# A change to a kernel

A Trainium2 kernel in raw Bass. Each change is traced through the code before it is run; then its result is given, and at the end why.

## The inputs

From the reference program:

~~~python
D_MODEL = 1024
BATCH = 1
SEQ = 256
DEPTH = 2
DEC_BATCH = 8
DEC_SEQ = 8
PAST_LEN = 2048
PAGE_SIZE = 128
SSD_HEAD_DIM = 64
SSD_WIDTH = D_MODEL
SSD_HEADS = SSD_WIDTH // SSD_HEAD_DIM
SSD_GROUPS = 2
SSD_STATE = 128
CONV_WIDTH = 4
CONV_DIM = SSD_WIDTH + 2 * SSD_GROUPS * SSD_STATE
SSD_CHUNK = 128
RET_HEADS = 4
RET_WIDTH = D_MODEL
RET_V_DIM = RET_WIDTH // RET_HEADS
RET_QK_DIM = RET_V_DIM // 2
RET_CHUNK = 128
ROPE_BASE = 10000.0
MIX_WIDTH = SSD_WIDTH + RET_WIDTH
IN_SIZES = (SSD_WIDTH, CONV_DIM, SSD_HEADS, RET_HEADS * RET_QK_DIM, RET_HEADS * RET_QK_DIM, RET_WIDTH, RET_WIDTH)
IN_DIM = SSD_WIDTH + CONV_DIM + SSD_HEADS + 2 * RET_HEADS * RET_QK_DIM + 2 * RET_WIDTH
N_MEM = 256
XA_HEADS = 4
XA_HEAD_DIM = D_MODEL // XA_HEADS
N_EGROUPS = 4
EXPERTS_PER_GROUP = 4
N_EXPERTS = N_EGROUPS * EXPERTS_PER_GROUP
TOP_K = 2
EXPERT_FF = D_MODEL // 2
RMS_EPS = 1e-6
kernel_name = 'hymba_ssd_retention_hmoe_decode_step'
~~~

The reference program's inputs, by name, type and shape:

~~~text
x_prompt: float32 [1, 256, 1024]
x_sample: float32 [8, 8, 1024]
mem_prompt: float32 [1, 256, 1024]
state_ssm: float32 [2, 8, 16, 64, 128]
state_conv: float32 [2, 8, 3, 1536]
state_ret: float32 [2, 8, 4, 128, 256]
cache_mem_k: float32 [2, 8, 256, 4, 256]
cache_mem_v: float32 [2, 8, 256, 4, 256]
norm_mix: float32 [2, 1024]
w_in: float32 [2, 1024, 5648]
conv_w: float32 [2, 4, 1536]
conv_b: float32 [2, 1536]
dt_bias: float32 [2, 16]
a_log: float32 [2, 16]
d_skip: float32 [2, 16]
ssd_gain: float32 [2, 1024]
ret_gain: float32 [2, 1024]
w_out: float32 [2, 2048, 1024]
norm_mem: float32 [2, 1024]
w_mq: float32 [2, 1024, 1024]
w_mk: float32 [2, 1024, 1024]
w_mv: float32 [2, 1024, 1024]
w_mo: float32 [2, 1024, 1024]
norm_ffn: float32 [2, 1024]
w_rg: float32 [2, 1024, 4]
b_rg: float32 [2, 4]
w_re: float32 [2, 1024, 16]
b_re: float32 [2, 16]
w_gate: float32 [2, 16, 1024, 512]
w_up: float32 [2, 16, 1024, 512]
w_down: float32 [2, 16, 512, 1024]
norm_final: float32 [1024]
~~~

## The kernel

This version passes the check below. Parts that the changes do not touch are left out, as marked.

~~~python
from contextlib import ExitStack
import numpy as np
import concourse.bass as bass
from concourse import mybir
F32 = mybir.dt.float32
ACT = mybir.ActivationFunctionType
ALU = mybir.AluOpType
AX = mybir.AxisListType
P = 128
DEPTH = 2
D = 1024
KD = D // P
# ... lines 13 to 15 left out
T = SEQ + NS
PAST = 2048
H, HD, G, N = 16, 64, 2, 128
CW = 4
CC = 12
RH, DK, DV = 4, 128, 256
M = 256
# ... lines 23 to 31 left out
BANK = 512
TOK0 = [0, 128, 256]
TOKN = [128, 128, 64]
SLAB = KD * P
QUAD = 4 * SLAB
# ... lines 37 to 43 left out
Q_MO = 34
Q_MOE = 36
QUADS = Q_MOE + 3 * E
GB = DB // 4
# ... lines 48 to 53 stand in the diff
assert Q_MOE % RING == 0 and (QUADS - Q_MOE) % WIDER == 0
LATER = (QUADS - Q_MOE) // WIDER
def slot_of(q):
    return q % RING if q < Q_MOE else (q - Q_MOE) % WIDER
# ... lines 58 to 63 left out
def layout_of(sizes):
    at, n = {}, 0
    for name, size in sizes:
        at[name] = n
        n += size
    return at, n
CONSTS = [("ident", P), ("ones", P), ("half", P), ("eps", 1),
# ... lines 71 to 81 left out
def constants():
# ... lines 83 to 86 left out
    put("ones", np.ones((P, P)))
    put("half", np.full((P, P), 0.5))
    half = DK // 2
# ... lines 90 to 107 left out
    start = np.ones(T)
# ... lines 109 to 111 left out
    put("eps", np.full((P, 1), EPS))
# ... lines 113 to 115 left out
def build(nc, stream, params, consts, x_in, mem_in, y_out, st_out, conv_out, mk_out, mv_out):
    with ExitStack() as ctx:
        def sb(name, *shape):
            return ctx.enter_context(nc.sbuf_tensor(name, [P, *shape], F32))
        def sem(name):
            return ctx.enter_context(nc.semaphore(name))
        ring = sb("ring", RING, QUAD)
        cst = sb("cst", CN)
        par = sb("par", DEPTH, PN)
# ... lines 125 to 127 left out
        work = sb("work", work_n)
        states_out = sb("states_out", 2, 2048)
# ... lines 130 to 133 left out
        mem = sb("mem", KD, M)
        k_mem = sb("k_mem", KD, M)
        head_tok = sb("head_tok", 10, H)
        dt_tok, acum_tok, last_tok = head_tok[:, 0:4, :], head_tok[:, 4:8, :], head_tok[:, 8:10, :]
        cbm = sb("cbm", G, P)
# ... lines 139 to 145 left out
        spilt = ctx.enter_context(nc.sbuf_tensor("spilt", [P, DEPTH], mybir.dt.int32))
        psum = ctx.enter_context(nc.psum_tensor("psum", [P, 8, BANK], F32))
        def view(tensor, at, *shape):
            n = int(np.prod(shape))
            v = tensor[:, at:at + n]
# ... lines 151 to 166 left out
        b_tok = view(work, 19268, 3, G * N)
        k_tok = view(work, 20036, 3, RH * DK)
        rot_tmp = view(work, 20036, 2, T)
        rstd6 = view(work, 13124, 6, T)
        x_gained = view(work, 3072, KD, T)
        hflat = h[:].rearrange("p a b -> p (a b)")
        x_last = hflat[:, 0:D]
        b_last = hflat[:, D:D + G * N]
        q_dec_s = hflat[:, 1280:1536].rearrange("p (h t) -> p h t", h=RH)
# ... lines 176 to 181 stand in the diff
        k_of = [k_tok[:, t, :] for t in range(3)] + [k_last]
        rows = work[:, 6144:6656]
        wide = view(work, 5376, 3, GB * P)
        vt_mem = view(work, 16196, KD, M)
        v_mem = view(work, 0, 2, D)
        q_all = view(work, 2048, KD, T)
        prob = view(work, 4608, XT, XH, M)
# ... lines 189 to 211 left out
        sflat = states_out[:].rearrange("p a b -> p (a b)")
# ... lines 213 to 232 left out
        def k_(name, n, rows_=P, at=0):
            return cst[0:rows_, CAT[name] + at:CAT[name] + at + n]
        ident, ones = k_("ident", P), k_("ones", P)
# ... lines 236 to 272 left out
        s_oout = sem("s_oout")
# ... lines 274 to 279 left out
        s_offtok = sem("s_offtok")
        s_offt = sem("s_offt")
        s_offadd = sem("s_offadd")
        s_otok = sem("s_otok")
# ... lines 284 to 290 stand in the diff
        s_sum6 = sem("s_sum6")
        s_rstd6 = sem("s_rstd6")
        s_mix = sem("s_mix")
        s_wout = sem("s_wout")
        s_xadd = sem("s_xadd")
        s_mem = sem("s_mem")
        s_mkv = sem("s_mkv")
        s_mkvout = sem("s_mkvout")
# ... lines 299 to 364 left out
        def sum_bank(L, k):
            return 0 if k == 1 or L == DEPTH else 7
# ... lines 367 to 374 left out
        def rows_of(t):
            if t < 2:
                return [(slice(0, P), cols(t))]
# ... lines 378 to 383 stand in the diff
            hb = BANK // LN[t]
            return hb, H // hb
        def batches(a):
            return a.rearrange("p (b n) -> p b n", b=4)
        @block.sync
        def _(sp):
            sp.dma_start(cst[:, 0:FIRST], consts[:, 0:FIRST]).then_inc(s_const, 16)
            sp.dma_start(x[:], x_in).then_inc(s_const, 16)
            sp.dma_start(par[:], params.rearrange("l p n -> p l n")).then_inc(s_const, 16)
            for L in range(DEPTH):
                for q in range(QUADS):
                    s, n = slot_of(q), use_of(L, q)
# ... lines 396 to 403 stand in the diff
                    sp.dma_start(slots[s], stream[L * QUADS + q]).then_inc(loaded[s], 16)
                    if L == 0 and q == RING - 1:
                        sp.dma_start(cst[:, FIRST:], consts[:, FIRST:]).then_inc(s_tables, 16)
                        sp.dma_start(mem[:], mem_in).then_inc(s_mem, 16)
                sp.wait_ge(s_spilt, L + 1)
                with sp.If(sp.value_load(spilt[P - 1:P, L:L + 1], min_val=0, max_val=1) > 0):
                    for e in range(E):
                        sp.wait_ge(d_start, L * (E + 1) + e + 1)
                        q = L * QUADS + Q_MOE + 6 * (e // 2)
                        for m in range(6):
                            sp.dma_start(all_w[:, m // 2, (m % 2) * 2048:(m % 2 + 1) * 2048]
# ... lines 415 to 417 left out
                with sp.Else():
                    sp.sem_inc(d_loaded, 96 * E)
        @block.tensor
        def _(pe):
# ... lines 422 to 429 left out
            def sums_of_squares(L, k):
                done = (L * NNORM + k) * KD
                if k == 0:
                    for j in range(KD):
                        pe.wait_ge(s_sq, done + j + 1)
                        mm = pe.matmul(psum[:, sum_bank(L, k), 0:T], ones, h[:, j, :], start=(j == 0), stop=(j == KD - 1))
                else:
                    pe.wait_ge(s_acc, (L * 2 + k) * (KD - 2))
                    pe.matmul(psum[:, sum_bank(L, k), 0:T], ones, rstd[:], start=True, stop=False)
                    pe.wait_ge(s_sq, done + KD)
                    mm = pe.matmul(psum[:, sum_bank(L, k), 0:T], ones, squares[:, 1, :], start=False, stop=True)
                mm.then_inc(s_sum, 1)
            def products(out, w, base, step, rhs, gained=None):
                for j in range(KD):
                    if gained is not None:
                        pe.wait_ge(s_gain, gained * KD + j + 1)
                    a = base + j * step
                    mm = pe.matmul(out, w[:, a:a + P], rhs[:, j, :], start=(j == 0), stop=(j == KD - 1))
                    if j == 0:
                        first(mm)
                return mm
# ... lines 451 to 454 left out
            def turned_rows(out, src, t):
                if t < 2:
                    return pe.transpose(out, src[:, cols(t)], ident)
                for j in range(4):
                    own = TILE0[t] + j * DS
                    mm = pe.matmul(out[32 * j:32 * j + DS, :], src[:, own:own + DS], ident, start=True, stop=True,
                                   skip_group_check=True)
                return mm
            def mixer(L):
# ... lines 464 to 469 left out
                def project(q0, chunks, banks=4, src=h, gained=None):
                    nonlocal n_proj
                    for c in chunks:
# ... lines 473 to 475 left out
                        products(psum[:, n_proj % banks, 0:T], w, (c % 4) * SLAB, P, src, gained).then_inc(s_proj, 1)
# ... lines 477 to 499 left out
                def turn(group, t):
# ... lines 501 to 504 left out
                    for i, src in enumerate(group):
                        mm = turned_rows(psum[:, b, i * P:(i + 1) * P], src, t)
# ... lines 507 to 525 left out
                for t in range(4):
                    for i, src in enumerate((dt_row, acum_row)):
                        pe.transpose(psum[:, b, (4 * i + t) * H:(4 * i + t + 1) * H],
                                     src[0:H, cols(t)] if t < 2 else wide[0:H, i, (t - 2) * P:(t - 1) * P],
# ... lines 530 to 535 left out
                def scores_cb(t):
                    for u in ((t,) if t < 2 else (2, 3)):
                        for g in range(G):
                            at = g * P + (u - t) * LG
                            for r, c in rows_of(u):
                                mm = pe.matmul(psum[r, 4, at:at + LN[u]], xbc[:, 8 + g, c], xbc[:, 10 + g, cols(u)],
                                               start=True, stop=True)
                    mm.then_inc(s_cb, 1)
                def broadcast(step):
# ... lines 545 to 549 left out
                    pe.matmul(psum[:, (5, 7)[step % 2], 0:BANK], ones[0:H, :], rows[0:H, :], start=True, stop=True)\
# ... lines 551 to 553 left out
                evacuated(n_proj - 1)
                n_mem = 0
                def project_memory(chunks):
                    nonlocal n_mem
# ... lines 558 to 567 stand in the diff
                def chunk_states(t):
                    pe.wait_ge(s_xdec, L * 4 + t + 1)
                    for g in range(G):
                        mm = pe.matmul(psum[:, 2 + g, 0:BANK], b_tok[:, t, g * N:(g + 1) * N],
                                       x_tok[:, t, g * BANK:(g + 1) * BANK], start=True, stop=True)
                    mm.then_inc(s_cs, 1)
                def retention_scores(t):
                    for u in ((t,) if t < 2 else (2, 3)):
                        n = LN[u]
                        for r in range(RH):
                            at = (u - t) * RH * n + r * n
                            for s, c in rows_of(u):
                                mm = pe.matmul(psum[s, 5, at:at + n], kq[:, r, c], kq[:, RH + r, cols(u)],
                                               start=True, stop=True)
                    mm.then_inc(s_score, 1)
                def turn_late(i):
# ... lines 584 to 586 left out
                    else:
                        for g in range(G):
# ... lines 589 to 592 left out
                for step in range(10):
# ... lines 594 to 622 left out
                    for hh in range(hb):
# ... lines 624 to 628 left out
                        if t == 1:
                            mm = pe.matmul(o, states_out[:, 0, hd * HD:(hd + 1) * HD],
# ... lines 631 to 633 left out
                for t in range(3):
# ... lines 635 to 638 left out
                    else:
                        pe.wait_ge(s_oout, L * 3 + t)
# ... lines 641 to 660 left out
                    else:
                        for gb in range(GB):
                            for r in range(RH):
                                for e in range(2):
                                    c = 2 * r + e
                                    at = (gb * RH + r) * LG
                                    mm = pe.matmul(psum[:, 7, c * NS + gb * LG:c * NS + (gb + 1) * LG],
                                                   v_of[2 + gb][:, r * DV + e * P:r * DV + (e + 1) * P],
                                                   decays[:, 0, at:at + LG], start=True, stop=True)
                        mm.then_inc(s_o, 1)
                def from_states(k):
# ... lines 672 to 677 left out
                    for i in range(RH if ret else G):
                        width = DV if ret else BANK
                        src = q_dec_s[:, i, :] if ret else xbc[:, 10 + i, tok(2)]
                        for j in range(4):
                            own = gb * LG + j * DS
                            a = j * 1024 + i * width
                            mm = pe.matmul(psum[32 * j:32 * j + DS, 5 + i * width // BANK,
                                                i * width % BANK:i * width % BANK + width],
                                           src[:, own:own + DS], w[:, a:a + width], start=True, stop=True,
# ... lines 687 to 727 left out
                    if k == 0:
                        project_memory(1)
                project_memory(1)
# ... lines 731 to 737 stand in the diff
                mm.then_inc(s_sum6, 1)
# ... lines 739 to 745 stand in the diff
                project_memory(16 - n_mem)
                pe.wait_ge(s_mkvout, (L + 1) * 16)
                def turn_values(i):
# ... lines 749 to 757 left out
                for j in range(KD):
# ... lines 759 to 761 left out
                    for i in range(2 * KD):
                        if j == 0 and i % KD == 0:
                            pe.wait_ge(s_mix, L * 2 + i // KD + 1)
                        a = (j % 2) * 2 * SLAB + i * P
                        src = xbc[:, i, :] if i < KD else kq[:, i - KD, :]
                        mm = pe.matmul(psum[:, j % 4, 0:T], w[:, a:a + P], src, start=(i == 0), stop=(i == 15))
# ... lines 768 to 774 left out
            def attention(L):
                pe.wait_ge(s_vtout, (L + 1) * 4)
                def queries(hp):
                    for c in range(4 * hp, 4 * hp + 4):
# ... lines 779 to 781 left out
                        products(psum[:, 4 + c % 4, 0:T], w, (c % 4) * SLAB, P, h,
# ... lines 783 to 786 left out
                def scores(hp):
                    pe.wait_ge(s_qout, L * KD + 4 * hp + 4)
                    for t in range(2):
                        if hp == 1:
                            pe.wait_ge(s_xexp, L * 8 + t + 1)
                        for rr in range(2):
                            for c in range(2):
                                k = 2 * (2 * hp + rr) + c
                                mm = pe.matmul(psum[:, t, rr * M:(rr + 1) * M], q_all[:, k, tok(t)], k_mem[:, k, :],
# ... lines 796 to 799 left out
                    for gb in range(GB):
# ... lines 801 to 804 left out
                        for rr in range(2):
                            for c in range(2):
                                k = 2 * (2 * hp + rr) + c
                                for b in range(4):
                                    own = SEQ + (4 * gb + b) * DS
                                    a = ((b * 2 + rr) * 2 + c) * M
                                    mm = pe.matmul(psum[32 * b:32 * b + DS, 2 + gb, rr * M:(rr + 1) * M],
                                                   q_all[:, k, own:own + DS], w[:, a:a + M],
# ... lines 813 to 878 left out
                for c in range(KD):
# ... lines 880 to 882 left out
                    products(psum[:, c % 4, 0:T], w, (c % 4) * SLAB, P, h).then_inc(s_wout, 1)
                    if c % 4 == 3:
                        free(Q_MO + c // 4)
            def moe(L):
                def turn_h(i):
# ... lines 888 to 890 left out
                    for c in range(4):
                        out, src = psum[rows_in(t, half), i % 5, c * P:(c + 1) * P], x_routed[:, 4 * half + c, tok(t)]
# ... lines 893 to 1048 left out
                if L == DEPTH - 1:
                    sums_of_squares(L + 1, 0)
            def dense(L):
# ... lines 1052 to 1056 left out
                with pe.Fori(0, E) as e:
                    pe.wait_ge(d_orow, L * E + e + 1)
                    pe.matmul(psum[:, 6, 0:T], ones[0:E, :], one_row[0:E, 0, :], start=True, stop=True)\
# ... lines 1060 to 1077 left out
            for L in range(DEPTH):
# ... lines 1079 to 1082 left out
        def _(act):
            def square(L, k, j):
                if k == 0:
                    dst = h[:, j, :]
                else:
                    dst = squares[:, j % 2, :]
                    if j >= 2:
                        act.wait_ge(s_acc, (L * 2 + k - 1) * (KD - 2) + max(1, j - 2))
                act.activation(dst, x[:, j, :], ACT.Square, scale=D ** -0.5).then_inc(s_sq, 1)
                if j == KD - 2:
                    warm()
            def warm():
                act.activation(table[0:1, 0:1], k_("eps", 1, 1), ACT.Ln)
            def inverse_rms(L, k):
                act.wait_ge(s_sum, L * NNORM + k + 1)
                act.activation(rstd[:], psum[:, sum_bank(L, k), 0:T], ACT.Ln, bias=k_("eps", 1))
                act.drain()
                act.activation(rstd[:], rstd[:], ACT.Exp, scale=-0.5).then_inc(s_rstd, 1)
            def mixer(L):
# ... lines 1102 to 1107 left out
                def memory(chunks):
                    nonlocal n_mem
                    for _ in range(chunks):
# ... lines 1111 to 1118 stand in the diff
                    nonlocal n_evac
                    act.wait_ge(s_proj, L * 45 + n_evac + 1)
                    act.activation(dst, psum[0:rows_, n_evac % banks, 0:T], func).then_inc(s_evac, 1)
                    n_evac += 1
                def turned(dst, width):
                    nonlocal nt
                    if nt < 12 or nt % 2 == 0:
                        act.wait_ge(s_t, L * 22 + nt + 1)
                        act.activation(dst, psum[:, 4 + nt % 4, 0:width], ACT.Copy).then_inc(s_tout[nt % 2], 1)
                    nt += 1
                for c in range(CC):
                    act.wait_ge(s_proj, L * 45 + n_evac + 1)
                    b = n_evac % 4
                    act.activation(raw[:, c, CW - 1:XS0], psum[:, b, 0:SEQ], ACT.Copy)
                    act.activation(raw[:, c, XS0:XW].rearrange("p (b j) -> p b j", b=DB)[:, :, CW - 1:],
                                   psum[:, b, SEQ:T].rearrange("p (b j) -> p b j", b=DB), ACT.Copy)\
# ... lines 1135 to 1141 left out
                act.activation(dt_tmp[0:H, 4, :], dt_tmp[0:H, 3, :], ACT.Ln)
# ... lines 1143 to 1164 left out
                for t in range(3):
                    turned(b_of[t], G * N)
                act.wait_ge(s_t, L * 22 + nt + 1)
                b = 4 + nt % 4
                act.activation(head_tok[:], psum[:, b, 0:10 * H].rearrange("p (t h) -> p t h", t=10), ACT.Copy)\
# ... lines 1170 to 1172 left out
                def late(i):
                    act.wait_ge(s_late, L * 3 + i + 1)
                    dst, src = ((x_last[:, 0:BANK], psum[:, 2, :]), (x_last[:, BANK:], psum[:, 3, :]),
                                (b_last, psum[:, 1, 0:G * N]))[i]
                    act.activation(dst, src, ACT.Copy).then_inc(s_lateout, 1)
                for step in range(10):
# ... lines 1179 to 1196 left out
                    if step == 4:
                        act.wait_ge(s_cs, L * 2 + 1)
                        act.activation(states_out[:, 0, 0:1024].rearrange("p (a b) -> p a b", a=2),
                                       psum[:, 2:4, :], ACT.Copy).then_inc(s_csout, 1)
# ... lines 1201 to 1206 left out
                    elif t == 3:
# ... lines 1208 to 1211 left out
                for t in range(3):
                    memory(1)
                    act.wait_ge(s_o, L * 3 + t + 1)
                    if t < 2:
                        act.activation(kq[:, :, tok(t)].rearrange("p (a b) t -> p a b t", a=2),
                                       psum[:, 2:4, :].rearrange("p a (b t) -> p a b t", b=4), ACT.Copy)\
                            .then_inc(s_oout, 1)
                    else:
                        act.activation(kq[:, :, tok(2)], psum[:, 7, :].rearrange("p (c t) -> p c t", c=KD), ACT.Copy)\
                            .then_inc(s_oout, 1)
                    if t == 0:
                        act.wait_ge(s_kv, L * 2 + 1)
                        act.activation(states_out[:, 0, 1024:2048].rearrange("p (a b) -> p a b", a=2),
                                       psum[:, 0:2, :], ACT.Copy).then_inc(s_kvout, 1)
                def off_to_tok(k):
                    act.wait_ge(s_off, L * 4 + k + 1)
                    act.activation(off_tok.rearrange("p (a n) -> p a n", a=2), psum[:, 5:7, :], ACT.Copy)\
# ... lines 1229 to 1239 left out
                act.wait_ge(s_gated, L * 2 + 2)
                act.activation(h[:, :, tok(2)], xbc[:, 0:KD, tok(2)], ACT.Square, scale=DV ** -0.5).then_inc(s_sq6, 1)
                memory(1)
# ... lines 1243 to 1256 stand in the diff
                for j in range(KD):
                    if 2 <= j < 6:
                        i = j - 2
                        act.wait_ge(s_vt, L * 4 + i + 1)
                        act.activation(v_mem[:, i // 2, (i % 2) * BANK:(i % 2 + 1) * BANK], psum[:, 4 + i % 2, :],
                                       ACT.Copy).then_inc(s_vtout, 1)
# ... lines 1263 to 1265 left out
            def attention(L):
                def exps(hp):
                    for i in range(XT):
                        u = 4 * hp + i
                        act.wait_ge(s_xmax, L * 8 + u + 1)
                        for rr in range(2):
                            act.activation(prob[:, i, 2 * hp + rr, :], psum[:, i, rr * M:(rr + 1) * M], ACT.Exp,
                                           bias=xmax[:, u, rr:rr + 1], scale=1.0 / 16,
                                           accum_out=xsum[:, u, rr:rr + 1])
                        act.drain().then_inc(s_xexp, 1)
                def prompt_out(hp):
                    for j in range(4 * hp, 4 * hp + 4):
                        act.wait_ge(s_xo, L * KD + j + 1)
                        act.activation(h[:, j, 0:SEQ], psum[:, 4 + j % 4, 0:SEQ], ACT.Copy).then_inc(s_xoout, 1)
                def sample_out(hp):
                    for gb in range(GB):
                        act.wait_ge(s_xos, L * 4 + 2 * hp + gb + 1)
                        act.activation(o_tok[:, gb, hp * BANK:(hp + 1) * BANK], psum[:, 2 * hp + gb, :], ACT.Copy)\
# ... lines 1284 to 1294 left out
            def moe(L):
                act.wait_ge(s_rtok, L + 1)
                act.activation(rstd_tok, psum[:, 5, 0:3], ACT.Copy)
                act.drain()
                for i in range(6):
# ... lines 1300 to 1302 left out
                    act.activation(h_tok[r, t, half * BANK:(half + 1) * BANK],
                                   psum[r, i % 5, :], ACT.Copy, scale=rstd_tok[r, t:t + 1])\
# ... lines 1305 to 1308 left out
                def packed(p, half):
# ... lines 1310 to 1313 left out
                    act.activation(h_packed[:, p % 2, 4 * half:4 * half + 4, :],
                                   psum[:, 4 + half, :].rearrange("p (j c) -> p j c", j=4), ACT.Copy)\
# ... lines 1316 to 1318 left out
                for p in range(PAIRS):
# ... lines 1320 to 1329 left out
                    act.activation(y_pair[:, 0:BANK], psum[:, 2, :], ACT.Copy).then_inc(s_y0, 1)
                act.wait_ge(s_spilt, L + 1)
                with act.If(act.value_load(spilt[P - 1:P, L:L + 1], min_val=0, max_val=1) > 0):
                    act.wait_ge(d_gt, L + 1)
                    act.activation(gate_row[0:E, :], psum[0:E, 5, 0:T], ACT.Copy).then_inc(d_grow, 1)
                    for e in range(E):
                        act.wait_ge(d_gb, L * E + e + 1)
                        act.activation(all_gates[:, e, :], psum[:, 6, 0:T], ACT.Copy).then_inc(d_gbout, 1)
# ... lines 1338 to 1355 left out
        def _(dve):
# ... lines 1357 to 1363 left out
            def gained(L, gain, dst, j):
                a = PAT[gain] + j
                dve.tensor_scalar(dst[:, j, :], x[:, j, :], par[:, L, a:a + 1], None, ALU.mult).then_inc(s_gain, 1)
            def add_to_x(L, k):
                for j in range(KD):
                    dve.wait_ge(s_wout, (L * 2 + k - 1) * KD + j + 1)
                    dve.tensor_tensor(x[:, j, :], x[:, j, :], psum[:, j % 4, 0:T], ALU.add).then_inc(s_xadd, 1)
                    if j >= 2:
# ... lines 1372 to 1374 left out
                        dve.tensor_tensor(rstd[:], so_far, squares[:, (j - 1) % 2, :], ALU.add).then_inc(s_acc, 1)
# ... lines 1376 to 1381 left out
            def mixer(L):
# ... lines 1383 to 1397 left out
                for j in range(2 * RH):
# ... lines 1399 to 1403 left out
                    dve.tensor_tensor(kq[:, j, :], own, k_("cos", T), ALU.mult).then_inc(s_vout, 1)
                    dve.drain()
                    dve.tensor_tensor(kq[:, j, :], kq[:, j, :], tmp, ALU.add).then_inc(s_rotated, 1)
# ... lines 1407 to 1474 left out
                for i in range(12, 21):
                    if i % 2 == 1:
                        dst, t, at, width = outs[i - 12]
# ... lines 1478 to 1529 left out
                for step in range(10):
# ... lines 1531 to 1553 left out
                    g0 = i * hb * G // H
# ... lines 1555 to 1557 left out
                    else:
                        e = e.rearrange("p (g h) l -> p g h l", g=G)
                        dve.tensor_tensor(e, e, cbm[:, :, (t - 2) * LG:(t - 1) * LG].unsqueeze(2)
                                          .broadcast_to([P, G, H // G, LG]), ALU.mult)
# ... lines 1562 to 1567 left out
                    if step == KD:
                        dve.wait_ge(s_cs, L * 2 + 2)
                        st = states_out[:, 0, 0:1024].rearrange("p (a b) -> p a b", a=2)
                        dve.tensor_tensor(st, st, psum[:, 2:4, :], ALU.add).then_inc(s_csout, 1)
# ... lines 1572 to 1583 left out
                    if t == 1:
                        st = states_out[:, 0, 0:1024].rearrange("p (h d) -> p h d", h=H)
# ... lines 1586 to 1588 left out
                for t in range(3):
                    dve.wait_ge(s_score, L * 3 + t + 1)
                    if t < 2:
                        dve.tensor_tensor(decays[:, 0, :], psum[:, 5, :], k_("decay", RH * P), ALU.mult)
                        if t == 1:
                            dve.tensor_tensor(decays[:, 1, :].rearrange("p (h l) -> p h l", h=RH),
                                              kq[:, RH:2 * RH, tok(t)],
                                              k_("qdecay", RH * P).rearrange("p (h l) -> p h l", h=RH), ALU.mult)
                    else:
                        dve.tensor_tensor(decays[:, 0, 0:RH * NS].rearrange("p (b n) -> p b n", b=GB),
                                          psum[:, 5, 0:RH * NS].rearrange("p (b n) -> p b n", b=GB),
                                          k_("decay_s", RH * LG).unsqueeze(1).broadcast_to([P, GB, RH * LG]), ALU.mult)
                        dve.tensor_tensor(q_dec_s.rearrange("p h (b j) -> p h b j", b=DB),
                                          kq[:, RH:2 * RH, tok(2)].rearrange("p h (b j) -> p h b j", b=DB),
                                          k_("qdecay_s", RH * DS).rearrange("p (h j) -> p h j", h=RH).unsqueeze(2)
                                          .broadcast_to([P, RH, DB, DS]), ALU.mult)
                    for u in ((t,) if t < 2 else (2, 3)):
                        kt = k_of[u].rearrange("p (h d) -> p h d", h=RH)
                        dve.tensor_tensor(kt, kt, k_("kend" if t < 2 else "kend_s", RH).unsqueeze(2)
                                          .broadcast_to([P, RH, DK]), ALU.mult)
                    dve.drain().then_inc(s_decayed, 1)
                    if t == 1:
                        dve.wait_ge(s_kv, L * 2 + 2)
                        for r in range(RH):
                            st = states_out[:, 0, 1024 + r * DV:1024 + (r + 1) * DV]
                            dve.scalar_tensor_tensor(out=st, in0=st, scalar=float(gam[r] ** P),
                                                     in1=psum[:, r // 2, (r % 2) * DV:(r % 2 + 1) * DV],
                                                     op0=ALU.mult, op1=ALU.add)
                        dve.drain().then_inc(s_kvout, 1)
# ... lines 1618 to 1627 stand in the diff
                        dve.wait_ge(s_batch, L * 8 + u + 1)
                        for i in range(2):
                            r = 2 * half + i
                            dve.scalar_tensor_tensor(out=so[:, :, i * DV:(i + 1) * DV],
                                                     in0=ws[:, :, r * DV:(r + 1) * DV], scalar=float(gam[r] ** DS),
                                                     in1=psum[:, 0:4, i * DV:(i + 1) * DV],
                                                     op0=ALU.mult, op1=ALU.add)
                    else:
                        h0 = half * H // G
                        dve.tensor_tensor(so.rearrange("p b (h d) -> p b h d", d=HD),
                                          ws[:, :, half * BANK:(half + 1) * BANK]
                                          .rearrange("p b (h d) -> p b h d", d=HD),
                                          last_s[:, h0:h0 + H // G, 4 * gb:4 * gb + 4].rearrange("p h b -> p b h")
                                          .unsqueeze(3).broadcast_to([P, 4, H // G, HD]), ALU.mult)
                        dve.wait_ge(s_batch, L * 8 + u + 1)
                        dve.drain()
                        dve.tensor_tensor(so, so, psum[:, 0:4, :], ALU.add)
                    dve.drain().then_inc(s_newst, 1)
                def add_off(k):
                    ret, gb = STATES[k]
                    own = slice(SEQ + gb * LG, SEQ + (gb + 1) * LG)
                    dst = (kq[:, :, own] if ret else xbc[:, 0:KD, own]).rearrange("p c (b j) -> p c b j", b=4)
                    dve.wait_ge(s_offt, L * 4 + k + 1)
                    for a in range(2):
                        d = dst[:, 4 * a:4 * a + 4]
                        ins = dve.tensor_tensor(d, d, psum[:, 5 + a, :].rearrange("p (c b j) -> p c b j", c=4, b=4)
                                                [:, :, :, 0:DS], ALU.add)
                    ins.then_inc(s_offadd, 1)
                dve.wait_ge(s_oout, (L + 1) * 3)
                for k in range(4):
                    ret, gb = STATES[k]
                    quad(dve, L, Q_STATE[k])
                    if not ret:
                        dve.wait_ge(s_off, L * 4 + k + 1)
                        dve.tensor_tensor(off_tok.rearrange("p (g h d) -> p g h d", g=G, h=H // G),
                                          psum[:, 5:7, :].rearrange("p g (h d) -> p g h d", h=H // G),
                                          grown[:, gb, :].rearrange("p (g h) -> p g h", g=G).unsqueeze(3)
                                          .broadcast_to([P, G, H // G, HD]), ALU.mult).then_inc(s_offtok, 1)
                    state_half(k, 0)
                    add_off(k)
                    if k == 3:
# ... lines 1669 to 1682 stand in the diff
                dve.wait_ge(s_rstd6, L * 2 + 1)
                for c in range(KD):
                    a = PAT["ssd_gain"] + c
                    ins = dve.scalar_tensor_tensor(out=xbc[:, c, :], in0=xbc[:, c, :], scalar=par[:, L, a:a + 1],
                                                   in1=rstd6[:, c // 4, :], op0=ALU.mult, op1=ALU.mult)
                ins.then_inc(s_mix, 1)
                dve.wait_ge(s_rstd6, L * 2 + 2)
                for c in range(KD):
                    a = PAT["ret_gain"] + c
                    dve.scalar_tensor_tensor(out=kq[:, c, :], in0=kq[:, c, :], scalar=par[:, L, a:a + 1],
                                             in1=rstd6[:, 2 + c // 2, :], op0=ALU.mult, op1=ALU.mult)
# ... lines 1694 to 1696 left out
            def attention(L):
# ... lines 1698 to 1710 left out
                def probabilities(hp):
                    for i in range(XT):
# ... lines 1713 to 1717 left out
                        dve.tensor_tensor(pr, pr, xsum[:, u, :].unsqueeze(2).broadcast_to([P, 2, M]), ALU.mult)\
# ... lines 1719 to 1738 left out
                probabilities(1)
                turned_probs(1)
                turned_out(0)
# ... lines 1742 to 1749 stand in the diff
                dve.wait_ge(s_route, L + 1)
                dve.wait_ge(s_rstd, L * NNORM + 3)
                dve.tensor_tensor(by_quarter, psum[:, 6, 0:T], rstd[:], ALU.mult).then_inc(s_quarter, 1)
# ... lines 1753 to 1756 left out
                dve.tensor_tensor(tl, psum[:, 7, 0:96].rearrange("p (t q) -> p t q", t=3)[:, :, 0:EG + E],
                                  par[:, L, a:a + EG + E].unsqueeze(1).broadcast_to([P, 3, EG + E]), ALU.add)
# ... lines 1759 to 1764 left out
                dve.tensor_tensor(ties, ties, k_("rank", EPG * EPG).rearrange("p (i j) -> p i j", i=EPG)
                                  .unsqueeze(1).broadcast_to([P, NQ, EPG, EPG]), ALU.mult)
                dve.drain()
                dve.tensor_tensor(beats, beats, ties, ALU.add)
                dve.drain()
                dve.tensor_reduce(place, beats, AX.X, ALU.add)
# ... lines 1771 to 1787 left out
                def choose(p):
                    dve.tensor_tensor(chosen[:, p].rearrange("p t (a c) -> p t a c", a=2),
                                      k_("slots", CAP).unsqueeze(1).unsqueeze(1).broadcast_to([P, 3, 2, CAP]),
                                      ranked[:, :, 2 * p:2 * p + 2].unsqueeze(3).broadcast_to([P, 3, 2, CAP]),
                                      ALU.is_equal).then_inc(s_chosen, 1)
                def added(p):
                    for j in range(KD):
                        dve.wait_ge(s_spread, (L * PAIRS + p) * KD + j + 1)
                        dve.tensor_tensor(x[:, j, :], x[:, j, :], psum[:, SPREAD[j % 4], 0:T], ALU.add)\
# ... lines 1797 to 1810 left out
                dve.tensor_reduce(gden, te[:, :, 0:EG], AX.X, ALU.add)
                dve.tensor_tensor(gates, te[:, :, EG:], sel, ALU.mult)
                dve.drain()
                dve.tensor_reduce(eden, gates, AX.X, ALU.add)
# ... lines 1815 to 1846 left out
                if L < DEPTH - 1:
                    for j in range(KD):
                        gained(L + 1, "norm_mix", x_gained, j)
                with dve.If(dve.value_load(spilt[P - 1:P, L:L + 1], min_val=0, max_val=1) > 0):
# ... lines 1851 to 1857 left out
                    with dve.Fori(0, E) as e:
                        dve.wait_ge(d_loaded, (L * E + e + 1) * 96)
                        for f in range(FC):
# ... lines 1861 to 1871 left out
                            for j in range(KD):
                                dve.wait_ge(d_down, seen * KD + j + 1)
                                dve.tensor_tensor(x[:, j, :], x[:, j, :], psum[:, 4 + j % 4, 0:T], ALU.add)\
                                    .then_inc(d_added, 1)
                        dve.drain().then_inc(d_start, 1)
                    if L < DEPTH - 1:
# ... lines 1878 to 1887 left out
            for L in range(DEPTH):
# ... lines 1889 to 1891 left out
            normed(DEPTH, "norm_final")
        @block.gpsimd
        def _(pool):
            for L in range(DEPTH):
                pool.wait_ge(s_raw_free, L + 1)
                pool.dma_start(conv_out[L], conv_tail[:]).then_inc(s_tstore, 16)
                pool.wait_ge(s_csout, L * 2 + 2)
                pool.wait_ge(s_kvout, L * 2 + 2)
# ... lines 1900 to 1906 stand in the diff
                pool.dma_start(mv_out[L], vt_mem[:]).then_inc(s_mvstore, 16)
            for i in range(2):
                c = slice(i * KD // 2, (i + 1) * KD // 2)
# ... lines 1910 to 1917 stand in the diff
def kernel(x_prompt, x_sample, mem_prompt, state_ssm, state_conv, state_ret, cache_mem_k, cache_mem_v,
           norm_mix, w_in, conv_w, conv_b, dt_bias, a_log, d_skip, ssd_gain, ret_gain, w_out,
           norm_mem, w_mq, w_mk, w_mv, w_mo, norm_ffn, w_rg, b_rg, w_re, b_re, w_gate, w_up, w_down,
# ... lines 1921 to 1939 left out
    stream = np.zeros((DEPTH, QUADS, P, QUAD), np.float32)
    for l in range(DEPTH):
        z, xbc, dt, q, k, v, g = [w_in[l][:, offs[i]:offs[i + 1]] for i in range(7)]
        st = stream[l]
        for at, w in ((Q_V, v), (Q_K, k), (Q_Q, q), (Q_XBC, xbc), (Q_Z, z), (Q_G, g), (Q_OUT, w_out[l]),
                      (Q_MO, f(w_mo)[l])):
            r = quads(slabs(w))
            st[at:at + len(r)] = r
# ... lines 1948 to 1956 left out
        kc = cache_mem_k[l].reshape(GB, 4, M, 2, 2, 2, P).transpose(3, 0, 6, 1, 4, 5, 2)
# ... lines 1958 to 1962 left out
        both = [a.transpose(0, 2, 4, 3, 1, 5).reshape(PAIRS, -1, P, QUAD) for a in (gu, wd)]
        st[Q_MOE:] = np.concatenate(both, 1).reshape(-1, P, QUAD)
    params = np.zeros((DEPTH, P, PN), np.float32)
    def put(name, l, a):
        params[l, :a.shape[0], PAT[name]:PAT[name] + a.shape[1]] = a
    for l in range(DEPTH):
# ... lines 1969 to 1981 left out
    ins = {
        "stream": stream.reshape(DEPTH * QUADS, P, QUAD),
# ... lines 1984 to 1998 left out
    both = np.empty((DEPTH, 1 + DB, P, 2, 1024), np.float32)
# ... lines 2000 to 2011 left out
~~~

## The check

Each version is built for the chip and then run in the instruction-level simulator with its race detector on. The run must end, and the outputs must be finite and agree with the reference within bounds. A version can fail by a data race, a semaphore race, a deadlock, NaN or inf, wrong values, a read of memory that it has not written, or a refusal by the build. The simulator fills memory that was never written with NaN and refuses most reads of bytes that still belong to an earlier tile.

## Change 1, to the kernel above

~~~diff
--- before.py
+++ after.py
@@ -48,6 +48,8 @@
 LG = 4 * DS
 TILE0 = [0, 128, 256, 256 + LG]
 LN = [128, 128, LG, LG]
+STORE_SLOT = [2, 0, 1, 2, 0, 1, 2, 0]
+STORES = [1 + STORE_SLOT.count(0), STORE_SLOT.count(1), STORE_SLOT.count(2)]
 STATES = [(1, 1), (0, 1), (1, 0), (0, 0)]
 XT = 2 + GB
 WIDER = 6
@@ -176,6 +178,7 @@
         off_tok = hflat[:, 1536:1536 + D]
         v_last = states_out[:, 1, 0:D]
         k_last = states_out[:, 1, D:D + RH * DK]
+        new_of = [states_out[:, 0, :], states_out[:, 1, :], work[:, 13124:13124 + 2048]]
         x_of = [x_tok[:, t, :] for t in range(3)] + [x_last]
         b_of = [b_tok[:, t, :] for t in range(3)] + [b_last]
         v_of = [v_tok[:, t, :] for t in range(3)] + [v_last]
@@ -284,7 +287,7 @@
         s_ott = sem("s_ott")
         s_batch = sem("s_batch")
         s_newst = sem("s_newst")
-        s_store = [sem(f"s_store{i}") for i in range(2)]
+        s_store = [sem(f"s_store{i}") for i in range(3)]
         s_gated = sem("s_gated")
         s_sq6 = sem("s_sq6")
         s_pair6 = sem("s_pair6")
@@ -378,6 +381,10 @@
             return [(slice(32 * j, 32 * j + DS), slice(TILE0[t] + j * DS, TILE0[t] + (j + 1) * DS)) for j in range(4)]
         def turned_by(L, i):
             return L * 11 + i // 2 + 1
+        def memory_out(c):
+            if c < 2:
+                return psum[:, 0, 0:M]
+            return psum[:, 7, 0:M] if c >= 6 and c % 2 == 0 else psum[:, 4, M:2 * M]
         def place_of(step):
             return (step // 4, step % 4) if step < 8 else (step - 6, 0)
         def heads_of(t):
@@ -396,8 +403,8 @@
                     if n >= 1:
                         sp.wait_ge(freed[s], n)
                     if q == Q_MOE + RING:
-                        for i in range(2):
-                            sp.wait_ge(s_store[i], 16 * (5 - i) * (L + 1))
+                        for i in range(3):
+                            sp.wait_ge(s_store[i], 16 * STORES[i] * (L + 1))
                     if q == Q_MOE + RING + 1:
                         sp.wait_ge(s_ottout, (L + 1) * 4)
                         sp.wait_ge(s_mvstore, 16 * (L + 1))
@@ -558,10 +565,13 @@
                     for _ in range(chunks):
                         c = n_mem
                         w = quad(pe, L, Q_MEM[c // 4])
-                        if c >= 1:
+                        if 1 <= c < 6:
                             pe.wait_ge(s_mkvout, L * 16 + c)
-                        out = psum[:, 0, 0:M] if c < 2 else psum[:, 4, M:2 * M]
-                        products(out, w, (c % 4) * SLAB, P, mem).then_inc(s_mkv, 1)
+                        elif c == 6:
+                            pe.wait_ge(s_oout, (L + 1) * 3)
+                        elif c > 6:
+                            pe.wait_ge(s_mkvout, L * 16 + c - 1)
+                        products(memory_out(c), w, (c % 4) * SLAB, P, mem).then_inc(s_mkv, 1)
                         n_mem += 1
                         if c % 4 == 3:
                             free(Q_MEM[c // 4])
@@ -731,7 +741,7 @@
                 pe.wait_ge(s_pair6, L * 2 + 1)
                 for g in range(G):
                     for i in range(2):
-                        mm = pe.matmul(psum[:, g, 0:T], k_("half", P), h[:, 4 * g + i, :],
+                        mm = pe.matmul(psum[:, 5 + g, 0:T], k_("half", P), h[:, 4 * g + i, :],
                                        start=(i == 0), stop=(i == 1))
                         if g + i == 0:
                             first(mm)
@@ -739,7 +749,7 @@
                 project_memory(1)
                 pe.wait_ge(s_pair6, L * 2 + 2)
                 for r in range(RH):
-                    mm = pe.matmul(psum[:, (2, 3, 5, 6)[r], 0:T], ones, h[:, 2 * r, :], start=True, stop=True)
+                    mm = pe.matmul(psum[:, r, 0:T], ones, h[:, 2 * r, :], start=True, stop=True)
                     if r == 0:
                         first(mm)
                 mm.then_inc(s_sum6, 1)
@@ -1111,8 +1121,7 @@
                         c = n_mem
                         act.wait_ge(s_mkv, L * 16 + c + 1)
                         dst = k_mem[:, c, :] if c < KD else vt_mem[:, c - KD, :]
-                        src = psum[:, 0, 0:M] if c < 2 else psum[:, 4, M:2 * M]
-                        act.activation(dst, src, ACT.Copy).then_inc(s_mkvout, 1)
+                        act.activation(dst, memory_out(c), ACT.Copy).then_inc(s_mkvout, 1)
                         n_mem += 1
                 nt = 0
                 def evac(dst, func=ACT.Copy, rows_=P, banks=4):
@@ -1243,14 +1252,14 @@
                 act.wait_ge(s_sum6, L * 2 + 1)
                 act.drain()
                 act.activation(h[:], kq[:], ACT.Square, scale=DV ** -0.5).then_inc(s_sq6, 1)
-                act.activation(rstd6[:, 0:2, :], psum[:, 0:2, 0:T], ACT.Ln, bias=k_("eps", 1))
+                act.wait_ge(s_store[2], 16 * STORES[2] * (L + 1))
+                act.activation(rstd6[:, 0:2, :], psum[:, 5:7, 0:T], ACT.Ln, bias=k_("eps", 1))
                 act.drain()
                 act.activation(rstd6[:, 0:2, :], rstd6[:, 0:2, :], ACT.Exp, scale=-0.5).then_inc(s_rstd6, 1)
                 memory(1)
                 act.wait_ge(s_sum6, L * 2 + 2)
-                for at in (2, 5):
-                    o = 2 if at == 2 else 4
-                    act.activation(rstd6[:, o:o + 2, :], psum[:, at:at + 2, 0:T], ACT.Ln, bias=k_("eps", 1))
+                for at in (0, 2):
+                    act.activation(rstd6[:, 2 + at:4 + at, :], psum[:, at:at + 2, 0:T], ACT.Ln, bias=k_("eps", 1))
                 act.drain()
                 act.activation(rstd6[:, 2:6, :], rstd6[:, 2:6, :], ACT.Exp, scale=-0.5).then_inc(s_rstd6, 1)
                 memory(16 - n_mem)
@@ -1618,10 +1627,10 @@
                 def state_half(k, half):
                     ret, gb = STATES[k]
                     u = 2 * k + half
-                    slot = u % 2
+                    slot = STORE_SLOT[u]
                     ws = batches(ring[:, Q_STATE[k] % RING, :])
-                    so = batches(states_out[:, slot, :])
-                    stores = (5 - slot) * L + 1 - slot + u // 2
+                    so = batches(new_of[slot])
+                    stores = STORES[slot] * L + (slot == 0) + STORE_SLOT[:u].count(slot)
                     if stores > 0:
                         dve.wait_ge(s_store[slot], 16 * stores)
                     if ret:
@@ -1669,14 +1678,15 @@
                         dve.drain()
                         dve.tensor_tensor(xbc[:, 0:KD, tok(2)], xbc[:, 0:KD, tok(2)], zv[:, :, tok(2)], ALU.mult)\
                             .then_inc(s_gated, 1)
+                        dve.wait_ge(s_sq6, L * 2 + 1)
+                        hg = h[:].rearrange("p (g i) t -> p g i t", g=G)
+                        dve.tensor_tensor(hg[:, :, 0:2, :], hg[:, :, 0:2, :], hg[:, :, 2:4, :], ALU.add)\
+                            .then_inc(s_pair6, 1)
                     state_half(k, 1)
                     dve.drain().then_inc(freed[Q_STATE[k] % RING], 1)
                     if k == 0:
                         dve.tensor_tensor(xbc[:, 0:KD, 0:SEQ], xbc[:, 0:KD, 0:SEQ], zv[:, :, 0:SEQ], ALU.mult)\
                             .then_inc(s_gated, 1)
-                dve.wait_ge(s_sq6, L * 2 + 1)
-                hg = h[:].rearrange("p (g i) t -> p g i t", g=G)
-                dve.tensor_tensor(hg[:, :, 0:2, :], hg[:, :, 0:2, :], hg[:, :, 2:4, :], ALU.add).then_inc(s_pair6, 1)
                 dve.wait_ge(s_sq6, L * 2 + 2)
                 hr = h[:].rearrange("p (r i) t -> p r i t", r=RH)
                 dve.tensor_tensor(hr[:, :, 0, :], hr[:, :, 0, :], hr[:, :, 1, :], ALU.add).then_inc(s_pair6, 1)
@@ -1742,8 +1752,8 @@
                 turned_out(1)
                 add_to_x(L, 2)
             def moe(L):
-                for i in range(2):
-                    dve.wait_ge(s_store[i], 16 * (5 - i) * (L + 1))
+                for i in range(3):
+                    dve.wait_ge(s_store[i], 16 * STORES[i] * (L + 1))
                 dve.wait_ge(s_tstore, 16 * (L + 1))
                 dve.wait_ge(s_mkstore, 16 * (L + 1))
                 dve.wait_ge(s_mvstore, 16 * (L + 1))
@@ -1900,7 +1910,7 @@
                 pool.dma_start(st_out[L, 0], states_out[:, 0, :]).then_inc(s_store[0], 16)
                 for u in range(8):
                     pool.wait_ge(s_newst, L * 8 + u + 1)
-                    pool.dma_start(st_out[L, 1 + u], states_out[:, u % 2, :]).then_inc(s_store[u % 2], 16)
+                    pool.dma_start(st_out[L, 1 + u], new_of[STORE_SLOT[u]]).then_inc(s_store[STORE_SLOT[u]], 16)
                 pool.wait_ge(s_mkvout, L * 16 + 8)
                 pool.dma_start(mk_out[L], k_mem[:]).then_inc(s_mkstore, 16)
                 pool.wait_ge(s_mkvout, L * 16 + 16)
@@ -1910,8 +1920,8 @@
                 pool.wait_ge(s_h, DEPTH * KD + (i + 1) * KD // 2)
                 pool.dma_start(y_out[:, c, :], h[:, c, :]).then_inc(s_ystore, 16)
             pool.wait_ge(s_ystore, 32)
-            for i in range(2):
-                pool.wait_ge(s_store[i], 16 * (5 - i) * DEPTH)
+            for i in range(3):
+                pool.wait_ge(s_store[i], 16 * STORES[i] * DEPTH)
             pool.wait_ge(s_mkstore, 16 * DEPTH)
             pool.wait_ge(s_mvstore, 16 * DEPTH)
             pool.wait_ge(s_tstore, 16 * DEPTH)
~~~

### Trace

1. Hunks in order.
 - `STORE_SLOT`, `STORES`: slot of each of 8 state stores, and totals.
 - `new_of`: three store buffers, `states_out` halves 0 and 1 and `work[13124:15172]`.
 - `s_store`: three semaphores.
 - `memory_out(c)`: bank 0 for c<2, bank 4 upper half for 2..5 and odd c, bank 7 for even c from 6.
 - sync: waits over three stores.
 - `project_memory`: new waits at c=6 and c>6.
 - PE sums: first pair to banks 5,6; four sums to banks 0..3.
 - ACT `memory`: same source function.
 - ACT `rstd6`: a wait on `s_store[2]`, new source banks.
 - DVE `state_half`: slot and store count.
 - DVE: first pair add moves ahead of `state_half(3, 1)`.
 - `moe` waits; Pool stores; Pool final waits.

2. Counts. Slot 0 holds u=1,4,7, slot 1 holds 2,5, slot 2 holds 0,3,6. So `STORES` = [4, 2, 3], the extra one in slot 0 being `st_out[L, 0]`. The total is 9, as before (5+4). In `state_half`: u=0 gives 3L, u=1 gives 4L+1, u=2 gives 2L, u=3 gives 3L+1, u=4 gives 4L+2, u=5 gives 2L+1, u=6 gives 3L+2, u=7 gives 4L+3. Each is the number of earlier stores from that slot. A later store on a slot follows a DVE write that waited for the earlier store in full, so two DMAs never fill one semaphore together. That is the hazard about which the Trainium skill's DMA page warns, and it does not arise.

3. Can u=0 overwrite live data in `work[13124:15172]`? `rstd6` starts at 13124 and `vt_mem` at 16196, a distance of 3072 = 3·1024. `b_tok` starts at 19268, another 3072 on. The declarations of `x_tok` and `v_tok` are left out, but the sizes fit those two gaps. In either order, tiles 0 and 1 fill 13124..15172 exactly, and tile 2, which the gb=0 states still need, starts at 15172. Tiles 0 and 1 are read by PE for the chunk states, the retention states and the outputs. DVE passed `s_cs` L*2+2, `s_kv` L*2+2 and then `dve.wait_ge(s_oout, (L + 1) * 3)` before its first `state_half`. The last output product precedes that `s_oout`. Those reads are over.

4. `states_out` half 1 holds `v_last` and `k_last`, used by gb=1 retention, which is k=0. It is now first written at u=2, in the ssd branch that writes before its batch wait. DVE has by then passed `s_batch` L*8+2 at u=1, so both batches of k=0 are complete. Half 0 is first written at u=1 after one `s_store[0]` completion in the layer. Both close.

5. `rstd6` covers 13124..15044, inside slot 2. ACT now writes it while stores may be in flight. The last store of slot 2 is u=6, and `act.wait_ge(s_store[2], 16 * STORES[2] * (L + 1))` requires 48(L+1). Pool starts that store on `s_newst` L*8+7, raised at the end of `state_half(3, 0)`, which precedes the pair add on DVE. Nothing Pool needs for it lies behind this ACT wait. Next-layer writes to the region by ACT come after the wait, and those by DVE come after `moe`'s `s_store` waits.

6. Does the moved pair add deadlock? DVE waits `s_sq6` L*2+1 just after raising `s_gated` L*2+2. ACT raises that count by squaring `xbc[:, 0:KD, tok(2)]` after `act.wait_ge(s_gated, L * 2 + 2)`. ACT lines just before are left out. The printed ones need only PE work up to k=3, and PE's u=7 batch needs banks 0..3 released by u=6, which DVE has already finished. No printed edge goes back to `state_half(3, 1)`.

7. Does earlier squaring destroy live `h` bytes? `x_last` and `b_last` serve k=1, `q_dec_s` serves k=2, and `off_tok` ends with `s_offt` for k=3, awaited in `add_off(3)` before `s_gated`. The u=7 batch takes tile 2, not `h`. ACT's second square waits `s_sum6` L*2+1, which follows PE's reads of the pair sums.

8. Banks 5 and 6 for the first sums: their last readers are the two `ins` of `add_off(3)` on DVE, issued before the add that raises `s_pair6`. DVE is strict FIFO, and a drain stands between `add_off(3)` and that add, at `dve.drain()` before the gating. PE waits `s_pair6` L*2+1. ACT reads `psum[:, 5:7, 0:T]` after `s_sum6`. All of 0:T has been written with `start` on the first matmul. Order of results g=0,1 matches `rstd6[:, 0:2]`.

9. Banks 0..3 for the four sums: PE waits `s_pair6` L*2+2, raised after `state_half(3, 1)`, whose `dve.drain()` follows its reads of `psum[:, 0:4, :]`. ACT maps at=0 to rows 2,3 and at=2 to rows 4,5, which is r order. The output products then reuse banks `j % 4`, and their first wait is only `s_mix` L*2+1, which follows the first `rstd6`. Could PE overwrite bank 0 while ACT's second Ln reads it? Before the output loop PE has `pe.wait_ge(s_mkvout, (L + 1) * 16)`, and ACT makes the remaining copies in `memory(16 - n_mem)` after that Ln, a drain and the Exp. Provided chunks remain there, this orders them; the exact count is partly left out.

10. Memory chunks. c=6 enters bank 7 after `s_oout` (L+1)*3, so ACT has copied retention output t=2 from bank 7. c=7 waits 16L+6, so chunk 5 has left bank 4. c=8 waits 16L+7, so chunk 6 has left bank 7. c=15 waits 16L+14, so chunk 13 has left bank 4. Each wait names the previous tenant of the same bank, and PE and ACT use different banks while one runs ahead. Later users, `turn_values` in banks 4,5 and queries in 4..7, come after `s_mkvout` 16(L+1). The state loop's printed products use 0..3 and 5,6.

11. Is chunk 6 possibly asked for before the third retention output, so that PE would wait on itself? Three ACT chunks are in the retention loop, the last before the t=2 copy. At most three earlier ones may exist. The step loop lines with them are left out, so this cannot be settled from the code.

12. Remaining hunks. The slices are [P, 2048], and `batches` divides them into four 512 columns. The Pool DMA reads SBUF, and every byte of slot 2 is written by `so` (4 × 512) before `s_newst`, which follows a drain. Sync, `moe` and final totals are 64, 32 and 48 per layer, matching step 2.

13. Finding: no fault on printed lines. The riskiest new access is slot 2 shared with `rstd6`, closed by ACT's `s_store[2]` wait. The residual risk is the unseen position of chunk 6, which would hang if misplaced. The forecast is a pass.

Verdict before the run: it passes the check (chance of passing: 83 in 100).

### Result

The version passed the check. It also gave the right result on a Trainium2 chip.

## Why change 1 passed

A near version failed with a data race:

~~~text
PsumBankConflict: PSUM bank conflict (core 0): DVE READ(psum) and the earlier PE WRITE(psum) both use PSUM bank 0, partitions 0-31, and nothing orders them: the earlier instruction is PE instruction #1026 and engine DVE is only synchronized with PE instructions through #1016.
Prior Instruction I-1905 :  PE Matmult out=[dt.float32@psum_set:[[4096, 128], [1, 320]]] in=[dt.float32@h_set+320:[[2560, 128], [1, 320]], dt.float32@cst_set+256:[[2797, 128], [1, 128]]] start_tensor_calc=False stop_tensor_calc=True tile_size=(128, 128) tile_position=(0, 0) 
[cut]
~~~

From that version to this one:

~~~diff
--- before.py
+++ after.py
@@ -742,5 +742,5 @@
                 for g in range(G):
                     for i in range(2):
-                        mm = pe.matmul(psum[:, g, 0:T], k_("half", P), h[:, 4 * g + i, :],
+                        mm = pe.matmul(psum[:, 5 + g, 0:T], k_("half", P), h[:, 4 * g + i, :],
                                        start=(i == 0), stop=(i == 1))
                         if g + i == 0:
@@ -750,5 +750,5 @@
                 pe.wait_ge(s_pair6, L * 2 + 2)
                 for r in range(RH):
-                    mm = pe.matmul(psum[:, (2, 3, 5, 6)[r], 0:T], ones, h[:, 2 * r, :], start=True, stop=True)
+                    mm = pe.matmul(psum[:, r, 0:T], ones, h[:, 2 * r, :], start=True, stop=True)
                     if r == 0:
                         first(mm)
@@ -1254,12 +1254,11 @@
                 act.activation(h[:], kq[:], ACT.Square, scale=DV ** -0.5).then_inc(s_sq6, 1)
                 act.wait_ge(s_store[2], 16 * STORES[2] * (L + 1))
-                act.activation(rstd6[:, 0:2, :], psum[:, 0:2, 0:T], ACT.Ln, bias=k_("eps", 1))
+                act.activation(rstd6[:, 0:2, :], psum[:, 5:7, 0:T], ACT.Ln, bias=k_("eps", 1))
                 act.drain()
                 act.activation(rstd6[:, 0:2, :], rstd6[:, 0:2, :], ACT.Exp, scale=-0.5).then_inc(s_rstd6, 1)
                 memory(1)
                 act.wait_ge(s_sum6, L * 2 + 2)
-                for at in (2, 5):
-                    o = 2 if at == 2 else 4
-                    act.activation(rstd6[:, o:o + 2, :], psum[:, at:at + 2, 0:T], ACT.Ln, bias=k_("eps", 1))
+                for at in (0, 2):
+                    act.activation(rstd6[:, 2 + at:4 + at, :], psum[:, at:at + 2, 0:T], ACT.Ln, bias=k_("eps", 1))
                 act.drain()
                 act.activation(rstd6[:, 2:6, :], rstd6[:, 2:6, :], ACT.Exp, scale=-0.5).then_inc(s_rstd6, 1)
~~~

The place most easily broken is the move of the first pair add ahead of `state_half(3, 1)`. That add raises `s_pair6` to L*2+1, which lets PE write the first sums while DVE may still read `psum[:, 0:4, :]` for the last state half. Before the change the add stood after that half, so DVE order protected banks 0 and 1.

The sums now go to `psum[:, 5 + g, 0:T]`. The last DVE readers of banks 5 and 6 are in `add_off(3)`, ahead of the `dve.drain()` and the add. The second sums take banks 0 to 3, but only after `pe.wait_ge(s_pair6, L * 2 + 2)`, raised after `state_half(3, 1)` and its drain.

The near version kept `psum[:, g, 0:T]`. Its message names a PE write to bank 0 from `h_set+320`, which is h chunk 1, with constants at 256, the place of `half`: g = 0, i = 1. DVE is ordered only through #1016, the write is #1026. The DVE reader is not printed; likely it is the add of u = 7. The deciding rule comes from the message and the Trainium skill's PSUM page: nothing may leave two engines unordered on one bank and quadrant.

The trace in hindsight. Steps 8 and 9 decided it: banks 5 and 6 are free by the moved add, and banks 0 to 3 only after the second pair add. Step 13 ranked slot 2 beside `rstd6` as riskiest; that is closed by `act.wait_ge(s_store[2], 16 * STORES[2] * (L + 1))`, but the near run broke on the banks instead. The store counts recount to 4, 2 and 3.

Step 3 inferred the layout of `x_tok` and `v_tok`; steps 6, 9 and 11 leaned on left-out lines. The pass settles that chunk 6 does not hang and that the version's orderings, printed and left out together, suffice for the checker; the chip run gave the right result.

To carry over. When a signal is raised earlier so that PE can start sooner, check which PSUM banks the work now following that signal on the signalling engine still reads, and give PE's new products banks whose last readers come before it.
